# Reordering of matmul groups and Vector-engine holds in the feed-forward up and down stages, with one operand-tile offset changed

A Trainium2 kernel in Tile, reviewed for correctness before it was run.

## The reference

~~~python
import numpy as np
import jax
import jax.numpy as jnp
from jax import lax
D_MODEL = 1024
BATCH = 1
SEQ = 512
DEPTH = 1
D_RNN = 1344
RNN_BLOCKS = 16
RNN_BLOCK_W = D_RNN // RNN_BLOCKS
RNN_CONV_W = 4
LRU_C = 8.0
N_HEADS = 16
N_KV = 4
HEAD_DIM = 64
GROUP = N_HEADS // N_KV
CMP_LEN = 32
CMP_STRIDE = 16
CMP_HIDDEN = 128
SEL_LEN = 64
N_SELECT = 16
WINDOW = 512
Q_BLOCK = 64
D_FF = 3 * D_MODEL
FFN_CONV_W = 3
EPS = 1e-6
NEG = -1e30
FORCE = 1e6
kernel_name = 'hybrid_rglru_nsa_convffn'
def rms_norm(x, g):
    x32 = x.astype(jnp.float32)
    y = x32 * lax.rsqrt(jnp.mean(x32 * x32, axis=-1, keepdims=True) + EPS)
    return (y * g.astype(jnp.float32)).astype(x.dtype)
def causal_dwconv(x, w, b):
    k = w.shape[0]
    y = lax.conv_general_dilated(x, w[:, None, :].astype(x.dtype), window_strides=(1,),
                                 padding=[(k - 1, 0)], dimension_numbers=('NWC', 'WIO', 'NWC'),
                                 feature_group_count=x.shape[-1])
    return y + b.astype(x.dtype)
def masked_softmax(s, mask):
    p = jax.nn.softmax(jnp.where(mask, s, NEG), axis=-1)
    return p * mask
def rg_lru(x, w_a, b_a, w_x, b_x, lam):
    bsz, s, _ = x.shape
    xb = x.reshape(bsz, s, RNN_BLOCKS, RNN_BLOCK_W)
    r = jax.nn.sigmoid(jnp.einsum('bsnc,ncd->bsnd', xb, w_a).reshape(bsz, s, D_RNN) + b_a)
    i = jax.nn.sigmoid(jnp.einsum('bsnc,ncd->bsnd', xb, w_x).reshape(bsz, s, D_RNN) + b_x)
    log_a = LRU_C * r.astype(jnp.float32) * jax.nn.log_sigmoid(lam.astype(jnp.float32))
    a = jnp.exp(log_a)
    u = jnp.sqrt(-jnp.expm1(2.0 * log_a)) * (i * x).astype(jnp.float32)
    def combine(lhs, rhs):
        a1, b1 = lhs
        a2, b2 = rhs
        return a1 * a2, a2 * b1 + b2
    _, h = lax.associative_scan(combine, (a, u), axis=1)
    return h.astype(x.dtype)
def compress(kv, pe, w1, w2):
    bsz, s, g, hd = kv.shape
    nc = (s - CMP_LEN) // CMP_STRIDE + 1
    pos = np.arange(nc)[:, None] * CMP_STRIDE + np.arange(CMP_LEN)[None, :]
    blocks = kv[:, pos] + pe[None, None, :, None, :]
    blocks = blocks.transpose(0, 3, 1, 2, 4).reshape(bsz, g, nc, CMP_LEN * hd)
    return jax.nn.gelu(blocks @ w1) @ w2
def overlap_matrix(nc, ns):
    i = np.arange(nc)[:, None]
    j = np.arange(ns)[None, :]
    lo = np.maximum(i * CMP_STRIDE, j * SEL_LEN)
    hi = np.minimum(i * CMP_STRIDE + CMP_LEN, (j + 1) * SEL_LEN)
    return jnp.asarray(np.maximum(hi - lo, 0) / CMP_STRIDE, dtype=jnp.float32)
def nsa(q, kc, vc, ks, vs, kw, vw, gates, q_norm_g, k_cmp_norm_g, k_slc_norm_g, k_win_norm_g,
        cmp_pe_k, cmp_w1_k, cmp_w2_k, cmp_pe_v, cmp_w1_v, cmp_w2_v):
    bsz, s, _ = q.shape
    f32 = jnp.float32
    scale = HEAD_DIM ** -0.5
    def heads(t, n):
        return t.reshape(bsz, s, n, HEAD_DIM)
    qh = rms_norm(heads(q, N_HEADS), q_norm_g)
    qh = qh.reshape(bsz, s, N_KV, GROUP, HEAD_DIM).transpose(0, 2, 3, 1, 4)
    k_cmp = rms_norm(compress(heads(kc, N_KV), cmp_pe_k, cmp_w1_k, cmp_w2_k), k_cmp_norm_g)
    v_cmp = compress(heads(vc, N_KV), cmp_pe_v, cmp_w1_v, cmp_w2_v)
    nc = k_cmp.shape[2]
    ns = s // SEL_LEN
    k_slc = rms_norm(heads(ks, N_KV), k_slc_norm_g).transpose(0, 2, 1, 3).reshape(bsz, N_KV, ns, SEL_LEN, HEAD_DIM)
    v_slc = heads(vs, N_KV).transpose(0, 2, 1, 3).reshape(bsz, N_KV, ns, SEL_LEN, HEAD_DIM)
    pad = ((0, 0), (0, 0), (WINDOW, 0), (0, 0))
    k_win = jnp.pad(rms_norm(heads(kw, N_KV), k_win_norm_g).transpose(0, 2, 1, 3), pad)
    v_win = jnp.pad(heads(vw, N_KV).transpose(0, 2, 1, 3), pad)
    g = jax.nn.sigmoid(gates).reshape(bsz, s, N_KV, GROUP, 3).transpose(0, 2, 3, 1, 4)
    overlap = overlap_matrix(nc, ns)
    cmp_end = np.arange(nc) * CMP_STRIDE + CMP_LEN - 1
    n_top = min(N_SELECT, ns)
    gather = jax.vmap(jax.vmap(lambda blk, ix: blk[ix]))
    jb = jnp.arange(ns)
    def block(qi):
        st = qi * Q_BLOCK
        t = st + jnp.arange(Q_BLOCK)
        qb = lax.dynamic_slice_in_dim(qh, st, Q_BLOCK, axis=3)
        gb = lax.dynamic_slice_in_dim(g, st, Q_BLOCK, axis=3)
        sc = jnp.einsum('bgrqd,bgcd->bgrqc', qb, k_cmp).astype(f32) * scale
        p_cmp = masked_softmax(sc, cmp_end[None, :] <= t[:, None])
        o_cmp = jnp.einsum('bgrqc,bgcd->bgrqd', p_cmp.astype(v_cmp.dtype), v_cmp)
        imp = jnp.einsum('bgrqc,cn->bgqn', p_cmp, overlap)
        cur = t // SEL_LEN
        causal_b = jb[None, :] <= cur[:, None]
        forced = (jb[None, :] == 0) | (jb[None, :] == cur[:, None]) | (jb[None, :] == cur[:, None] - 1)
        rank = jnp.where(causal_b, jnp.where(forced, FORCE, imp), -FORCE)
        _, idx = lax.top_k(rank, n_top)
        kg = gather(k_slc, idx)
        vg = gather(v_slc, idx)
        kpos = idx[..., None] * SEL_LEN + jnp.arange(SEL_LEN)
        ok = (idx <= cur[:, None])[..., None] & (kpos <= t[:, None, None])
        sc = jnp.einsum('bgrqd,bgqnld->bgrqnl', qb, kg).astype(f32) * scale
        p = masked_softmax(sc.reshape(bsz, N_KV, GROUP, Q_BLOCK, n_top * SEL_LEN),
                           ok.reshape(bsz, N_KV, 1, Q_BLOCK, n_top * SEL_LEN))
        o_slc = jnp.einsum('bgrqm,bgqmd->bgrqd', p.astype(vg.dtype),
                           vg.reshape(bsz, N_KV, Q_BLOCK, n_top * SEL_LEN, HEAD_DIM))
        kwb = lax.dynamic_slice_in_dim(k_win, st, WINDOW + Q_BLOCK, axis=2)
        vwb = lax.dynamic_slice_in_dim(v_win, st, WINDOW + Q_BLOCK, axis=2)
        kp = st - WINDOW + jnp.arange(WINDOW + Q_BLOCK)
        okw = (kp[None, :] <= t[:, None]) & (kp[None, :] > t[:, None] - WINDOW) & (kp[None, :] >= 0)
        sc = jnp.einsum('bgrqd,bgkd->bgrqk', qb, kwb).astype(f32) * scale
        pw = masked_softmax(sc, okw)
        o_win = jnp.einsum('bgrqk,bgkd->bgrqd', pw.astype(vwb.dtype), vwb)
        return gb[..., 0:1] * o_cmp + gb[..., 1:2] * o_slc + gb[..., 2:3] * o_win
    out = lax.map(block, jnp.arange(s // Q_BLOCK))
    return out.transpose(1, 0, 4, 2, 3, 5).reshape(bsz, s, N_HEADS * HEAD_DIM)
def setup_inputs(seed: int = 0) -> dict:
    key = jax.random.key(seed)
    k = jax.random.split(key, 28)
    def nrm(kk, shape, scale):
        return jax.random.normal(kk, shape, jnp.float32) * scale
    d, hd = D_MODEL, HEAD_DIM
    n_in = 2 * D_RNN + N_HEADS * hd + 6 * N_KV * hd + 3 * N_HEADS + 2 * d
    u = jax.random.uniform(k[9], (D_RNN,), jnp.float32, 0.9, 0.999)
    sg = u ** (1.0 / LRU_C)
    lam = jnp.log(sg) - jnp.log1p(-sg)
    return {
        'x': nrm(k[0], (BATCH, SEQ, d), 1.0),
        'norm1_g': 1.0 + nrm(k[1], (d,), 0.02),
        'w_in': nrm(k[2], (d, n_in), d ** -0.5),
        'rnn_conv_w': nrm(k[3], (RNN_CONV_W, D_RNN), RNN_CONV_W ** -0.5),
        'rnn_conv_b': nrm(k[4], (D_RNN,), 0.02),
        'rg_w_a': nrm(k[5], (RNN_BLOCKS, RNN_BLOCK_W, RNN_BLOCK_W), RNN_BLOCK_W ** -0.5),
        'rg_b_a': nrm(k[6], (D_RNN,), 0.02),
        'rg_w_x': nrm(k[7], (RNN_BLOCKS, RNN_BLOCK_W, RNN_BLOCK_W), RNN_BLOCK_W ** -0.5),
        'rg_b_x': nrm(k[8], (D_RNN,), 0.02),
        'lru_lambda': lam,
        'w_rnn_out': nrm(k[10], (D_RNN, d), D_RNN ** -0.5),
        'q_norm_g': 1.0 + nrm(k[11], (hd,), 0.02),
        'k_cmp_norm_g': 1.0 + nrm(k[12], (hd,), 0.02),
        'k_slc_norm_g': 1.0 + nrm(k[13], (hd,), 0.02),
        'k_win_norm_g': 1.0 + nrm(k[14], (hd,), 0.02),
        'cmp_pe_k': nrm(k[15], (CMP_LEN, hd), 0.1),
        'cmp_w1_k': nrm(k[16], (CMP_LEN * hd, CMP_HIDDEN), (CMP_LEN * hd) ** -0.5),
        'cmp_w2_k': nrm(k[17], (CMP_HIDDEN, hd), CMP_HIDDEN ** -0.5),
        'cmp_pe_v': nrm(k[18], (CMP_LEN, hd), 0.1),
        'cmp_w1_v': nrm(k[19], (CMP_LEN * hd, CMP_HIDDEN), (CMP_LEN * hd) ** -0.5),
        'cmp_w2_v': nrm(k[20], (CMP_HIDDEN, hd), CMP_HIDDEN ** -0.5),
        'w_attn_out': nrm(k[21], (N_HEADS * hd, d), (N_HEADS * hd) ** -0.5),
        'w_out': nrm(k[22], (d, d), d ** -0.5),
        'norm2_g': 1.0 + nrm(k[23], (d,), 0.02),
        'w_up': nrm(k[24], (d, 2 * D_FF), d ** -0.5),
        'ffn_conv_w': nrm(k[25], (FFN_CONV_W, 2 * D_FF), FFN_CONV_W ** -0.5),
        'ffn_conv_b': nrm(k[26], (2 * D_FF,), 0.02),
        'w_down': nrm(k[27], (D_FF, d), D_FF ** -0.5),
    }
def reference(x, norm1_g, w_in, rnn_conv_w, rnn_conv_b, rg_w_a, rg_b_a, rg_w_x, rg_b_x, lru_lambda,
              w_rnn_out, q_norm_g, k_cmp_norm_g, k_slc_norm_g, k_win_norm_g, cmp_pe_k, cmp_w1_k, cmp_w2_k,
              cmp_pe_v, cmp_w1_v, cmp_w2_v, w_attn_out, w_out, norm2_g, w_up, ffn_conv_w, ffn_conv_b, w_down):
    kvw = N_KV * HEAD_DIM
    sizes = [D_RNN, D_RNN, N_HEADS * HEAD_DIM] + [kvw] * 6 + [3 * N_HEADS, D_MODEL, D_MODEL]
    splits = np.cumsum(sizes)[:-1].tolist()
    for _ in range(DEPTH):
        h = rms_norm(x, norm1_g)
        proj = h @ w_in
        (rx, rgate, q, kc, vc, ks, vs, kw, vw, nsa_g, mg_rnn, mg_attn) = jnp.split(proj, splits, axis=-1)
        hr = rg_lru(causal_dwconv(rx, rnn_conv_w, rnn_conv_b), rg_w_a, rg_b_a, rg_w_x, rg_b_x, lru_lambda)
        y_rnn = (hr * jax.nn.gelu(rgate)) @ w_rnn_out
        o = nsa(q, kc, vc, ks, vs, kw, vw, nsa_g, q_norm_g, k_cmp_norm_g, k_slc_norm_g, k_win_norm_g,
                cmp_pe_k, cmp_w1_k, cmp_w2_k, cmp_pe_v, cmp_w1_v, cmp_w2_v)
        y_attn = o @ w_attn_out
        x = x + (jax.nn.sigmoid(mg_rnn) * y_rnn + jax.nn.sigmoid(mg_attn) * y_attn) @ w_out
        up = causal_dwconv(rms_norm(x, norm2_g) @ w_up, ffn_conv_w, ffn_conv_b)
        gate, val = jnp.split(up, 2, axis=-1)
        x = x + (jax.nn.gelu(gate) * val) @ w_down
    return x
_drawn_inputs = setup_inputs
def setup_inputs(seed=0):
    import zlib
    import numpy as np
    out = dict(_drawn_inputs(seed))
    spreads = {}
    factors = {'norm1_g': 6.662,
     'rg_b_a': 24.75,
     'rg_b_x': 8.0,
     'q_norm_g': 8.0,
     'k_cmp_norm_g': 50.155,
     'k_slc_norm_g': 8.0,
     'k_win_norm_g': 8.0,
     'cmp_pe_k': 8.0,
     'cmp_pe_v': 27.536,
     'norm2_g': 15.532,
     'ffn_conv_b': 15.375,
     'rnn_conv_b': 3.635}
    for name, (base, spread) in spreads.items():
        noise = np.random.default_rng([zlib.crc32(name.encode()), seed]).standard_normal(out[name].shape)
        drawn = base * np.exp(spread * noise) if base else spread * noise
        out[name] = jnp.asarray(drawn.astype(out[name].dtype))
    for name, factor in factors.items():
        out[name] = (out[name] * factor).astype(out[name].dtype)
    return out
~~~

## The kernel before

This version passed the check below.

Parts that the change does not touch are left out, as marked.

~~~python
from contextlib import ExitStack, nullcontext
import numpy as np
import concourse.bass as bass
import concourse.tile as tile
from concourse import mybir
F32 = mybir.dt.float32
F32R = mybir.dt.float32r
I32 = mybir.dt.int32
AF = mybir.ActivationFunctionType
ALU = mybir.AluOpType
AX = mybir.AxisListType
PSUM = bass.MemoryType.PSUM
S = 512
D = 1024
D_RNN = 1344
D_FF = 3072
CH = 126
NCH = 11
NEG = -8e30
EPS = 1e-6
KO = D // 128
FC = D_FF // 128
P_G1, P_G2, P_KS, P_KW, P_KC, P_QG = 0, 8, 16, 17, 18, 19
P_CW, P_CB, P_BA, P_BX, P_LAM = 20, 64, 75, 86, 97
P_FW, P_FB = 108, 252
NP_ = 300
C_ID, C_ONE, C_MASK, C_CM, C_C01, C_BO, C_RM, C_HL = 0, 128, 256, 768, 896, 1024, 1026, 1030
NC_ = 1032
FILLS = [("q", 2), ("q", 3), ("qn", 1), ("k", 1), ("mga", 0), ("mga", 1), ("q", 4), ("q", 5), ("kf", 2), ("qn", 2),
         ("v", 1), ("mga", 2), ("q", 6), ("mga", 3), ("q", 7), ("qn", 3)]
FILLS += [("mga", 4), ("kf", 3)] + [("mga", c) for c in range(5, 8)] + [("mgr", c) for c in range(8)]
FILL_RATE = 1.8
PRO = 5
FILL_MORE = {(0, 0): 2, (0, 1): 1.5, (1, 5): 0.8, (4, 0): 0.8, (4, 1): 1.5, (4, 2): 1.2, (4, 3): 0.5, (7, 3): 1, (8, 0): 2, (12, 1): 2, (15, 1): 1}
FILL_CP = 1.2
LAG = 2
STEPS = (1, 1, 2, 2, 0, 0)
CMP_AT, CSTEP = 3, 4
# ... lines 39 to 41 left out
HPRI = 200
DVE_LO = (("q", 0), ("w1v", 0), ("w1v", 1))
NPL = 6
# ... lines 45 to 47 left out
SUM_AT, SUM_RATE = 20, ((43, 0.65), (54, 2.0), (80, 4.0), (97, 1.3), (108, 0.9), (110, 9.0), (999, 2.8))
WLEAD = 2
SKEW = {t: 4 if t == "t1" else 16 for t in ("t1", "t2", "t3", "t4", "b11", "b22", "b21")}
ACC1, ACC2 = (0, 1, 2, 5, 8, 11), (0, 1, 2, 5, 8)
EARLY = "mmSSSmmSSmmm"
RNN_STEPS = ("rx0 rx1 rx2 rx3 rg0 rx4 rx5 rg1 scan0 rgate0 rgate1 rg2 rgate2 rgate3 rx6 gelu0 rx7 rgate4 rgate5 rg3 "
             "scan1 rx8 rx9 rgate6 rx10 rgate7 gelu1 rgate8 rg4 rg5 scan2 rgate9 gelu2")
RNN_STEPS = [(s.rstrip("0123456789"), int(s.lstrip("abcdefghijklmnopqrstuvwxyz"))) for s in RNN_STEPS.split()]
MERGE = ("roa0 roa1 roa2 rob0 a0 a1 roa3 b0 b1 roa4 rob1 a2 b2 roa5 a3 b3 roa6 rob2 a4 b4 a5 b5 roa7 rob3 "
         "a6 b6 a7 b7").split()
def weight_plan():
# ... lines 59 to 73 left out
    p += [("wo", c, 1024) for c in range(8)]
    for j in range(NPL):
        p += [("up", j, 1024), ("up", FC + j, 1024)]
    p += [("u1", NPL, 1024), ("u2", NPL, 1024)]
    for j in range(NPL, FC):
        p += [("u1", j + 1, 1024), ("u2", j + 1, 1024)] * (j + 1 < FC) + [("u3", j, 1024), ("u4", j, 512)]
    for n in range(FC // 2):
# ... lines 81 to 84 left out
PLAN = weight_plan()
WIDX = {(n, c): i for i, (n, c, _) in enumerate(PLAN)}
# ... lines 87 to 94 left out
class Kern:
    def __init__(self, tc, nc, a, out):
# ... lines 97 to 102 left out
        self.sum_at = SUM_AT
        self.sum_done = NPL - 1
        self.rp2 = None
    def wtiles(self, rp=None, one=True):
        one = one and rp is not None
        raw = (rp or self.wp).tile([128, 1024], F32, name="wraw", bufs=1 if one else 2)
        hi = self.wp.tile([128, 1024], F32R, name="whi", bufs=3)
        lo = self.wp.tile([128, 1024], F32R, name="wlo", bufs=3)
        return raw, hi, lo
    def dtiles(self, i):
        if (i - WIDX[("d1", 0)]) % 4 == 3:
            return [self.fo.tile([128, 1024], F32R, name=t, tag=g) for t, g in (("whi", "t4h"), ("wlo", "t4l"))]
        return [self.wp.tile([128, 1024], F32R, name=t, bufs=3) for t in ("whi", "wlo")]
    def skewed(self, tag, name=None):
        o = SKEW[tag[:-1]]
        t = self.fo.tile([128, 1088], F32R, name=name or tag, tag=tag)
        return t[:, o:o + 1024].rearrange("p (k c) -> p k c", k=4)
    def dtile(self, n, shape, dtype, name, tags):
        if n % 3 == 0:
            return self.fd.tile(shape, dtype, name=name)
        return self.fo.tile(shape, dtype, name=name, tag=tags[n % 3 - 1])
    def _wprep(self, i, rp=None, pri=None):
        nc = self.nc
        name, c, n = PLAN[i]
        more = self.rp2 if rp is None and i % 2 else None
        if name == "w2":
            raw = self.ea.tile([128, n], F32, name="w2r")
            hi, lo = (self.wp.tile([128, 1024], F32R, name=t, bufs=3) for t in ("whi", "wlo"))
        elif name in ("d1", "d2", "d3", "d4"):
            m = c + FC // 2 * (name == "d4")
            if name in ("d1", "d4") and m:
                self.down_load(m + 2)
                with self.tc.issue_after(self.last_lo.ins):
                    self.down_sums(m)
            raw = self.dn_raw.pop((name, c))
# ... lines 138 to 152 left out
        for o, e, src in q:
            dma = nc.sync.dma_start(raw[:, o:e], src)
        while self.sum_at <= i and q:
            with self.tc.issue_after(dma.ins):
                next(self.sum_steps, None)
            self.sum_at += next(r for n, r in SUM_RATE if self.sum_at < n)
        with self.tc.high_priority(self.wpri if pri is None else pri):
            self.last_hi = nc.scalar.copy(hi[:, :n], raw[:, :n])
            if self.pool_lo and (name, c) not in DVE_LO or (name, c) == ("d4", 1):
                for o in range(0, n, 256):
                    e = slice(o, min(o + 256, n))
                    nc.gpsimd.tensor_sub(lo[:, e], raw[:, e], hi[:, e].bitcast(F32))
            else:
                e = 512 if name == "rob" else n
                held = (self.last_rk if name == "w1v" else
                        self.held_tap if name in ("d1", "d2") and c == 1 else
                        self.last_mix if name in ("d3", "d4") and c in (1, 2) else None)
                with self.tc.issue_after(held.ins) if held else nullcontext():
                    self.last_lo = nc.vector.tensor_sub(lo[:, :e], raw[:, :e], hi[:, :e].bitcast(F32))
                if (name, c) == ("d2", 1):
                    self.held_lo = self.last_lo
        if name == "rob":
            r = rows(NCH - 1)
            b = lambda x: x[:r, 512:].rearrange("p (m b c) -> p m b c", m=2, b=2)[:, :, 1]
            with self.tc.high_priority(HPRI):
                nc.vector.tensor_sub(b(hi), b(raw), b(hi).bitcast(F32))
        if name == "rg" and n == 1024:
            x = hi[:, 512:]
            with self.tc.high_priority(HPRI):
# ... lines 182 to 191 left out
    def mm3(self, ps, wt, cols, rhs, first, last, rows=128):
        nc = self.nc
        wh, wl = (w[:rows, cols] for w in wt)
        xh, xl = (x[:rows] for x in rhs)
        nc.tensor.matmul(ps, wh, xh, start=first, stop=False)
        nc.tensor.matmul(ps, wh, xl, start=False, stop=False)
        nc.tensor.matmul(ps, wl, xh, start=False, stop=last)
    def proj_g(self, name, c):
        wt = self.w(name, c)
        ps = self.mmps()
        for k in range(KO):
            self.mm3(ps, wt, slice(128 * k, 128 * k + 128), (self.xh[:, k], self.xl[:, k]), k == 0, k == KO - 1)
            yield
        return ps
    def mmps(self):
        if self.early is None:
            return self.ps.tile([128, S], F32, name="mm", bufs=self.mmb)
        tag = EARLY[self.early]
        self.early += 1
        return self.ps.tile([128, S], F32, name="em", tag={"m": "mm", "S": "S"}[tag], bufs={"m": 2, "S": 3}[tag])
# ... lines 212 to 226 left out
    def norm_in(self, k, x, gcol):
        nc = self.nc
        g = self.pp[:, gcol + k:gcol + k + 1]
        nc.scalar.activation(self.xh[:, k], x, AF.Copy, scale=g)
        return nc.vector.scalar_tensor_tensor(self.xl[:, k], x, g, self.xh[:, k].bitcast(F32), ALU.mult, ALU.subtract)
    def norm_sq(self, k, x, pool):
        nc = self.nc
        if k == 0:
            self.sqa = pool.tile([128, S], F32, name="sqa")
            nc.scalar.activation(self.sqa, x, AF.Square)
        else:
            sq = pool.tile([128, S], F32, name="sq", bufs=2)
            nc.scalar.activation(sq, x, AF.Square)
            nc.gpsimd.tensor_tensor(self.sqa, self.sqa, sq, ALU.add)
    def build(self):
        tc, nc, a = self.tc, self.nc, self.a
        tp = lambda name, **kw: tc.tile_pool(name=name, bufs=1, reuse_waits="tile", **kw)
        L = ExitStack()
        with L:
            L.enter_context(tp("rpad", side="right")).tile([128, 56], F32, name="rpad")
# ... lines 247 to 249 left out
            drp = self.drp = L.enter_context(tc.tile_pool(name="drp", bufs=1, space=bass.MemoryType.DRAM))
            self.mg = {}
            for n in ("mga", "mgr"):
                for c in range(8):
                    self.mg[n, c] = drp.tile([128, S], F32, name=f"{n}{c}")
            self.pp = self.cst.tile([128, NP_], F32, name="pp")
            self.cc = self.cst.tile([128, NC_], F32, name="cc")
            self.ones = self.cst.tile([128, 128], F32R, name="ones")
            self.rstd = self.cst.tile([128, S], F32, name="rstd")
            self.rstdt = self.cst.tile([128, 4], F32, name="rstdt")
            nc.scalar.dma_start(self.pp, a["pp"])
            self.ident = self.cc[:, C_ID:C_ID + 128]
            self.xh = xp.tile([128, KO, S], F32R, name="xh")
            self.xl = xp.tile([128, KO, S], F32R, name="xl")
            R2 = ExitStack()
            with R2:
                with tp("at") as self.at, ExitStack() as at_ps, tc.manual_schedule(engines={mybir.EngineType.PE}):
# ... lines 267 to 275 left out
                    self.ot = otp.tile([128, KO, S], F32, name="ot")
# ... lines 277 to 286 left out
                self.ma = mgp.tile([128, KO, S], F32, name="ma")
                PB = ExitStack()
# ... lines 289 to 292 left out
            with tp("hgp", side="right") as self.hgp:
# ... lines 294 to 298 left out
                with tp("mrg") as self.mr:
                    self.mh = self.mr.tile([128, KO, S], F32R, name="mh")
                    self.ml = self.mr.tile([128, KO, S], F32R, name="ml")
                    self.merge()
                    self.xn = mgp.tile([128, KO, S], F32, name="xn", tag="ma")
# ... lines 304 to 314 left out
    def norm1(self):
# ... lines 316 to 319 left out
        x = at.tile([128, KO, S], F32, name="x")
        msp = self.ps.tile([128, S], F32, name="msp", tag="O", bufs=1)
        warm = self.ea.tile([128, S], F32R, name="warm")
# ... lines 323 to 334 left out
        for j in range(4):
            for i in range(2):
                k = 2 * j + i
                raw, hi, lo = wt[i]
                self.split(hi[:, c[j]], lo[:, c[j]], raw[:, c[j]])
                xl = self.norm_in(k, x[:, k], P_G1)
                if i == 1:
                    for kk in (k - 1, k):
                        o = slice(128 * kk, 128 * kk + 128)
                        for n, (x2, y) in enumerate(((1, self.xh), (1, self.xl), (2, self.xh))):
                            for ps, w in zip(pss, wt):
                                nc.tensor.matmul(ps, w[x2][:, o], y[:, kk], start=(kk + n == 0),
                                                 stop=(kk == KO - 1 and n == 2))
                if k == KO - 1:
                    self._wprep(2, self.ea, 20)
                    nc.sync.dma_start(self.cc, a["cc"])
        self.wpos = 3
        sqa = at.tile([128, S], F32, name="sqa")
        for k in range(KO):
# ... lines 354 to 356 left out
            sq = sqa if k == 0 else at.tile([128, S], F32, name="sq", bufs=3)
            with self.tc.issue_after(self.last_hi.ins):
                nc.scalar.activation(sq, x[:, k], AF.Square)
            if k:
                with self.tc.issue_after(xl.ins):
                    nc.vector.tensor_tensor(sqa, sqa, sq, ALU.add)
        self.rstd2t = self.cst.tile([128, 4], F32, name="rstd2t")
        e = at.tile([128, 4, 128], F32, name="rse")
        def token_rstd():
# ... lines 366 to 369 left out
            m = at.tile([128, 4], F32, name="rsm")
            w = at.tile([128, 4], F32, name="rsw")
# ... lines 372 to 376 left out
        def row_rstd():
            pt = self.ps.tile([128, S], F32, name="T", bufs=2)
# ... lines 379 to 387 left out
    def before_heads(self, pss):
        nc, at = self.nc, self.at
        self.gkq = self.cst.tile([128, 3], F32, name="gkq")
        nc.vector.tensor_scalar(self.gkq, self.pp[:, P_KS:P_KS + 3], self.pp[:, P_QG:P_QG + 1], None, op0=ALU.mult)
        self.G = at.tile([128, 4, 48], F32, name="G")
# ... lines 393 to 417 left out
    def due(self, n):
        while self.queue and self.queue[0][0] <= 0 and (n or not self.queue[0][2]):
            n -= self.queue[0][2]
            self.queue.pop(0)[1]()
    def short_ps(self, shape):
        tag, n = ("S", 3) if self.gather else ("T", 2)
        return self.ps.tile(shape, F32, name="sp", tag=tag, bufs=n)
    def heads(self):
# ... lines 426 to 448 left out
        for h in range(16):
            nx = self.scores(h + 1) if h < 15 else iter(())
            at = self.attend(h, cur, mid)
            for step, ns in enumerate(STEPS):
                if step == (CSTEP if h else CSTEP + 1) and h % 4 == 0:
                    self.cmp_probs(h // 4)
                    fill(FILL_CP)
                if step == CMP_AT and h % 4 == 3 and h < 15:
                    cs = self.cmp_scores(h // 4 + 1)
                next(at, None)
# ... lines 459 to 466 left out
    def fills(self):
        nc = self.nc
        for kind, c in FILLS:
# ... lines 470 to 480 left out
            else:
                ps = yield from self.proj_g(kind, c)
                g = self.mgo.tile([128, S], F32, name="mgo", bufs=2)
# ... lines 484 to 488 left out
    def compress_in(self, kind, pss):
        nc, at = self.nc, self.ea
        f = at.tile([128, 4, 8, 35], F32, name="cf", bufs=1)
# ... lines 492 to 501 left out
        ch = at.tile([128, 2, 4, 8, 35], F32R, name="ch" + kind, tag="ch", bufs=2)
        flat = lambda t: t.rearrange("p g m q -> p (g m q)")
        setattr(self, "ch" + kind, ch)
        def rest():
            with nullcontext() if kind == "k" else self.tc.issue_after(self.last_sq.ins):
                nc.scalar.copy(flat(ch[:, 0]), flat(f))
            nc.vector.tensor_sub(flat(ch[:, 1]), flat(f), flat(ch[:, 0]).bitcast(F32))
# ... lines 509 to 512 left out
    def compress_hid(self, kind):
# ... lines 514 to 528 left out
        t = at.tile([128, 4, 34], F32, name="ct", bufs=2)
        nc.scalar.copy(t, ps[:, 1])
        nc.vector.tensor_add(t, t, ps[:, 0])
        b = at.tile([128, 1], F32, name="cb", bufs=2)
        nc.vector.tensor_copy(b, t[:, 0, 32:33])
        hid = at.tile([128, 4, 32], F32, name="hid" + kind)
        with self.tc.issue_after(self.last_rke.ins) if kind == "k" else nullcontext():
            nc.scalar.activation(hid, t[:, :, 0:32], AF.Gelu_apprx_tanh, bias=b)
        if kind == "k":
            self.hk = at.tile([128, 2, 128], F32R, name="hk")
            self.split(self.hk[:, 0], self.hk[:, 1], hid.rearrange("p g i -> p (g i)"))
        else:
            self.hv = [at.tile([128, 4, 4, 32], F32R, name=n) for n in ("hv", "hvl")]
# ... lines 542 to 545 left out
    def compress_out(self):
# ... lines 547 to 556 left out
        self.vc2 = keep.tile([128, 2, 4, 64], F32R, name="vc2")
# ... lines 558 to 561 left out
        kc = at.tile([128, 128], F32, name="kcn")
        k2 = at.tile([128, 128], F32, name="kc2")
        y = at.tile([128, 128], F32, name="kcy")
        t = at.tile([128, 128], F32, name="kct")
        nc.scalar.copy(kc, ps)
        nc.scalar.activation(k2, ps, AF.Square)
        self.kcs = keep.tile([128, 4, 2, 32], F32R, name="kcs")
        def rest():
            ms = self.ps.tile([128, 128], F32, name="T", bufs=2)
# ... lines 571 to 577 left out
    def head_ms(self, ps, dst):
        nc, at = self.nc, self.at
        sq = at.tile([128, S], F32, name="hsq", tag="scr", bufs=2)
# ... lines 581 to 589 left out
    def head_rms(self, dst, msb, n, post):
        nc, at = self.nc, self.at
        bc = lambda t: t.rearrange("p (t o) -> p t o", o=1).to_broadcast([128, 4, n])
        y = at.tile([128, 4, n], F32, name="rmy", bufs=2)
        t = at.tile([128, 4, n], F32, name="rmt", bufs=2)
# ... lines 595 to 598 left out
    def k_pair(self, p):
        nc, at = self.nc, self.at
        raws = []
        msb = at.tile([128, 4, 4], F32, name="kms", bufs=2)
        for x, name in enumerate(("ks", "kw")):
            ps = yield from self.proj_g(name, p)
            raw = at.tile([128, S], F32, name="kraw", bufs=2)
# ... lines 606 to 608 left out
        rk = at.tile([128, 4, 4], F32, name="rk", bufs=2)
# ... lines 610 to 617 left out
        def expand(x):
            es[x] = at.tile([128, 4, 2, 64], F32, name="rke", tag="scr", bufs=2)
# ... lines 620 to 627 left out
    def k_fin(self, g, x):
        nc, at = self.nc, self.at
        if x == 0:
            self.kfull[g] = tuple(at.tile([128, 2, S], F32R, name=n, bufs=2) for n in ("kh", "kl"))
# ... lines 632 to 640 left out
    def q_proj(self, c):
        nc, at = self.nc, self.at
        ps = yield from self.proj_g("q", c)
        if c % 2 == 0:
            self.qms[c // 2] = at.tile([128, 4, 4], F32, name="qms", bufs=2)
        self.head_ms(ps, self.qms[c // 2][:, :, 2 * (c % 2):2 * (c % 2) + 2])
        for g in range(2):
            q = at.tile([128, S], F32R, name="qs", bufs=8)
# ... lines 649 to 653 left out
    def q_norm(self, g):
        rq = self.at.tile([128, 4, 4], F32, name="rq", bufs=2)
        self.head_rms(rq, self.qms[g], 4, 0.125)
        self.rq[g] = rq
    def v_pair0(self):
        nc, at = self.nc, self.at
        n, kk = 304, 3
        pss = [self.ps.tile([128, n], F32, name="v0", tag=t, bufs=b) for t, b in (("S", 3), ("S", 3), ("O", 1), ("S", 3))]
# ... lines 662 to 682 left out
    def v_split(self, p, t, ps):
        nc = self.nc
        rs = self.rstdt[:, t:t + 1]
        v = self.at.tile([128, 4, 128], F32R, name="v", bufs=8)
# ... lines 687 to 690 left out
    def v_pair(self, p):
# ... lines 692 to 694 left out
        for t in range(4):
            ps = self.ps.tile([128, n], F32, name="mm", bufs=self.mmb)
# ... lines 697 to 706 left out
    def cmp_scores(self, g):
        nc, at = self.nc, self.at
        s = self.hd.tile([128, 4, 4, 32], F32, name="cs", bufs=1)
        lo = self.hd.tile([128, 4, 4, 32], F32, name="cl", bufs=1)
        for r2 in range(2):
            ps = self.ps.tile([128, 2, 4, 64], F32, name="S", bufs=3)
# ... lines 713 to 724 left out
        m = self.hd.tile([128, 16], F32, name="cmx", bufs=2)
        nc.vector.tensor_reduce(m, s3, axis=AX.X, op=ALU.max)
        b16 = lambda t: t.rearrange("p (a o) -> p a o", o=1).to_broadcast([128, 16, 32])
        rqt = self.hd.tile([128, 4, 4], F32, name="rqt", bufs=2)
# ... lines 729 to 732 left out
        sm = self.hd.tile([128, 16], F32, name="csm", bufs=2)
# ... lines 734 to 738 left out
        p = self.hd.tile([128, 4, 4, 32], F32, name="cl", bufs=1)
# ... lines 740 to 742 left out
    def cmp_probs(self, g):
        nc, at = self.nc, self.at
        p = self.cp
        T = self.ps.tile([128, S], F32, name="T", bufs=2)
        for t in range(4):
            nc.tensor.transpose(T[:, 128 * t:128 * t + 128], p[:, t].rearrange("p r i -> p (r i)"), self.ident)
        self.pc = [self.hd.tile([128, S], F32R, name=f"cp{r}", bufs=1) for r in range(2)]
# ... lines 750 to 755 left out
        self.vcp = self.hd.tile([128, 2, 128], F32R, name="vcp", bufs=1)
# ... lines 757 to 759 left out
    def scores(self, h):
# ... lines 761 to 766 left out
        mx = self.hd.tile([128, 2, 4], F32, name="mx", bufs=2)
        sm = self.hd.tile([128, 2, 4], F32, name="sm", bufs=2)
        bs = self.hd.tile([128, 2, 4], F32, name="bs", bufs=2)
        s = {}
        for i, xs in ((0, (0, 1)), (1, (0, 1)), (2, (0,)), (3, (0,)), (2, (1,)), (3, (1,))):
# ... lines 772 to 774 left out
            ps = self.ps.tile([128, len(xs), n], F32, name="S", bufs=3)
            nc.tensor.matmul(ps, qt, kh[:, xs[0]:xs[-1] + 1, 0:n], start=True, stop=False)
            nc.tensor.matmul(ps, qt, kl[:, xs[0]:xs[-1] + 1, 0:n], start=False, stop=True)
            for x in xs:
                s[i, x] = self.hd.tile([128, n], F32, name=f"s{i}", bufs=4)
# ... lines 780 to 794 left out
    def attend(self, h, s, mid):
        nc, at = self.nc, self.at
        g, p = h // 4, h // 8
        if h == 0:
            self.hd.tile([128, 48], F32, name="hpad")
        O = self.ps.tile([128, S], F32, name="O", bufs=1)
        first = [True]
        def pv(lhsT, rhs, q0, last=False):
            for n, r in enumerate(rhs):
                nc.tensor.matmul(O[:, q0:S], lhsT, r, start=first[0], stop=(last and n == len(rhs) - 1))
                first[0] = False
        pend = []
        for bank in ([(0, 0)], [(0, 1), (0, 3)], [(1, 1), (1, 3)], [(1, 0)], [(0, 2), (1, 2)]):
            T = self.ps.tile([128, S], F32, name="T", bufs=2)
# ... lines 809 to 813 left out
            th = self.hd.tile([128, S], F32R, name="pth", bufs=5)
            tl = self.hd.tile([128, S], F32R, name="ptl", bufs=5)
# ... lines 816 to 837 left out
        t = at.tile([128, S], F32, name="olo", tag="scr", bufs=2)
        nc.scalar.copy(t[0:64], O[64:128])
        nc.vector.tensor_tensor(self.ot[o, h // 2], O[0:64], t[0:64], ALU.add)
    def out_split(self, otl):
        self.oh = otl.tile([128, KO, S], F32R, name="oh")
        self.ol = otl.tile([128, KO, S], F32R, name="ol")
        for k in range(KO):
            self.split(self.oh[:, k], self.ol[:, k], self.ot[:, k])
    def renorm(self, k):
        nc = self.nc
        x = self.xr.tile([128, S], F32, name="xr", bufs=2)
# ... lines 849 to 851 left out
    def attn_out(self):
# ... lines 853 to 859 left out
        for m in range(8):
            wt = self.w("ao", m) if m else wt
            ps = self.ps.tile([128, S], F32, name="mm", bufs=self.mmb)
            for k in range(KO):
                self.mm3(ps, wt, slice(128 * k, 128 * k + 128), (oh[:, k], ol[:, k]), k == 0, k == KO - 1)
            if m < 4:
                self.renorm(2 * m)
                self.renorm(2 * m + 1)
            ins = nc.vector.tensor_mul(self.ma[:, m], ps, self.ma[:, m]).ins
            if m == 3:
                with self.tc.issue_after(ins):
                    self.c8 = self.lru_c8()
                    self.npw = self.cst.tile([128, 3 * FC + 8], F32, name="npw")
# ... lines 873 to 876 left out
    def tab(self, *args, **kw):
        with self.tc.issue_after(self.last_tab.ins):
            self.last_tab = self.nc.scalar.activation(*args, **kw)
    def lru_exp(self):
        lam = self.pp[:, P_LAM:P_LAM + NCH]
        self.lt = self.cst.tile([128, NCH], F32, name="lt")
        self.ly = self.cst.tile([128, NCH], F32, name="ly")
# ... lines 884 to 886 left out
    def lru_c8(self):
        nc = self.nc
        lam = self.pp[:, P_LAM:P_LAM + NCH]
        c8 = self.cst.tile([128, NCH], F32, name="c8")
        t, y = self.lt, self.ly
        s = self.cst.tile([128, NCH], F32, name="ls")
# ... lines 893 to 906 left out
    def rnn(self):
# ... lines 908 to 911 left out
        gs = {NCH - 1: self.hgp.tile([128, S], F32, name="g", tag=f"l{NCH - 1}")}
        def rx(c):
            ps = self.proj("rx", c)
            u = rn.tile([128, S + 32], F32, name="u", bufs=2)[:, 0:S + 3]
# ... lines 916 to 919 left out
            xc = rn.tile([128, S], F32, name="xc", bufs=6)
# ... lines 921 to 923 left out
            xch = rn.tile([128, S], F32R, name="xch", bufs=5)
            xcl = rn.tile([128, S], F32R, name="xcl", bufs=5)
            self.split(xch, xcl, xc)
            if (c ^ 1) < NCH:
                st[c ^ 1] = rn.tile([128, S], F32R, name="st", bufs=4)
# ... lines 929 to 932 left out
        def gates(t, xs):
# ... lines 934 to 937 left out
            for o in range(n)[::-1]:
                for gi in range(2):
                    pss[o, gi] = self.ps.tile([128, S], F32, name="mm", bufs=self.mmb)
                    b = gi * n + o
                    self.mm3(pss[o, gi], wt, slice(128 * b, 128 * b + 128), xs[o][1:], True, n == 1, rows(2 * t + o))
            for o in range(n)[::-1]:
# ... lines 944 to 949 left out
                r = rn.tile([128, S], F32, name="r", bufs=6)
                iv = self.hgp.tile([128, S], F32, name="iv", tag=f"h{c}")
# ... lines 952 to 956 left out
        def scan(batch):
            av = {}
            for c, r, iv in batch:
                av[c] = rn.tile([128, S], F32, name="a", bufs=4)
                self.tab(av[c], r, AF.Exp, scale=c8[:, c:c + 1])
                self.tab(r, r, AF.Tanh, scale=c8[:, c:c + 1])
                tm = rn.tile([128, S], F32, name="tm", bufs=2)
# ... lines 964 to 970 left out
        def rgate(c):
            ps = self.proj("rgate", c)
            gs[c] = self.hgp.tile([128, S], F32, name="g", tag=f"l{c}")
# ... lines 974 to 980 left out
        def gelu(cs):
            for c in cs:
                n = rows(c)
                self.tab(gs[c][:n], gs[c][:n], AF.Gelu_apprx_tanh)
                hg = rn.tile([128, S], F32, name="hg", bufs=2)
                nc.vector.tensor_mul(hg[:n], gs[c][:n], hc[c][:n])
                self.hgh[c] = self.hgp.tile([128, S], F32R, name="hgh", tag=f"h{c}")
                self.hgl[c] = self.hgp.tile([128, S], F32R, name="hgl", tag=f"l{c}")
                self.split(self.hgh[c][:n], self.hgl[c][:n], hg[:n])
                if c == NCH - 1:
                    self.hgb = self.hgp.tile([128, S], F32R, name="hgb")
# ... lines 992 to 1007 left out
    def merge(self):
        nc, mr = self.nc, self.mr
        sg, ps = {}, {}
        def part(m, w, cs):
            for i, c in enumerate(cs):
                self.mm3(ps[m], w, slice(128 * i, 128 * i + 128), (self.hgh[c], self.hgl[c]), c == 0, False, CH)
        def early(m):
            sg[m] = mr.tile([128, S], F32, name="sg", bufs=5)
# ... lines 1016 to 1018 left out
            ps[m] = self.ps.tile([128, S], F32, name="mm", bufs=self.mmb)
            part(m, w, range(8))
        for step in MERGE:
            kind, m = step[:-1], int(step[-1])
# ... lines 1023 to 1038 left out
    def w_out(self):
        nc, mr = self.nc, self.mr
        for m in range(8):
            wt = self.w("wo", m)
            ps = self.ps.tile([128, S], F32, name="mm", bufs=self.mmb)
            for k in range(KO):
                self.mm3(ps, wt, slice(128 * k, 128 * k + 128), (self.mh[:, k], self.ml[:, k]), k == 0, k == KO - 1)
            xr = mr.tile([128, S], F32, name="xr", bufs=2)
# ... lines 1047 to 1056 left out
        ms = self.ps.tile([128, S], F32, name="misc")[:, 0:8].rearrange("p (t c) -> p t c", t=4)
# ... lines 1058 to 1060 left out
        small = lambda n: mr.tile([128, 4], F32, name=n)
        m, y, w = small("rsm"), small("rsy"), small("rsw")
        e = mr.tile([128, 4, 128], F32, name="rse")
# ... lines 1064 to 1068 left out
        with self.tc.high_priority(HPRI):
            pt = self.ps.tile([128, S], F32, name="mm", bufs=self.mmb)
# ... lines 1071 to 1075 left out
    def sums(self):
        nc, a = self.nc, self.a
        self.ws = {}
        def first(j, h):
            if h == 0:
                self.ws[j] = self.drp.tile([128, 2048], F32, name=f"ws{j}")
            o = slice(64 * h, 64 * h + 64)
            nc.sync.dma_start(self.ws[j][o], a["wi"][j, o])
        def add(dst, src):
            nc.gpsimd.dma_start(dst, src, accum_op=ALU.add, max_dma_last_dim=8192)
        js = list(range(NPL, FC))
        for n in range(len(js) + 3):
            for h in range(2):
# ... lines 1089 to 1100 left out
        N = FC // 2
        for n in range(N + 2):
            if n < N:
                self.ds[n] = self.drp.tile([64, 2048], F32, name=f"dn{n}")
# ... lines 1105 to 1135 left out
    def down_sums(self, m):
        n, late = m % (FC // 2), m // (FC // 2)
        if late and n not in ACC2:
            g = self.dn_raw[("d3", n)]
            self.nc.vector.tensor_tensor(g[:, 0:512], g[:, 0:512], g[:, 512:], ALU.add)
        elif not late and n not in ACC1:
            g, s = self.dn_raw[("d1", n)], self.dn_raw[("d2", n)]
            self.nc.vector.tensor_tensor(s[:, 0:512], s[:, 0:512], g[:, 0:512], ALU.add)
    def ffn(self):
# ... lines 1145 to 1147 left out
        f = [ff.tile([128, 8, S], F32, name="f0")]
# ... lines 1149 to 1151 left out
        def conv(src, c, neg=False, after=None):
            tap = lambda j: npw[:, j * FC + c - FC:j * FC + c - FC + 1] if neg else pc(P_FW, j * nu + c)
            y = ff.tile([128, S], F32, name="y", bufs=4)
            nc.scalar.activation(y, src, AF.Identity, bias=pc(P_FB, c), scale=tap(2))
            for j in (1, 0):
                n = 2 - j
                with self.tc.issue_after(after) if after else nullcontext():
                    self.last_tap = nc.vector.scalar_tensor_tensor(y[:, n:], src[:, 0:S - n], tap(j), y[:, n:],
                                                                   ALU.mult, ALU.add)
# ... lines 1161 to 1170 left out
        SB = {}
        FO = ExitStack()
        tp = lambda name, **kw: self.tc.tile_pool(name=name, bufs=1, reuse_waits="tile", **kw)
        for _ in range(4):
            ff.tile([128, S], F32, name="y", bufs=4)
        fo = self.fo = FO.enter_context(tp("fo"))
        def op(name, src):
            SB[name] = [self.skewed(name + h) for h in ("h", "l")]
            self.split(*SB[name], src)
        def prep(x, tmp):
            for k in range(KO):
# ... lines 1182 to 1184 left out
            lo, hi = slice(0, 256), slice(256, 512)
            b11, b12, b21, b22 = x[:, 0:4, lo], x[:, 0:4, hi], x[:, 4:8, lo], x[:, 4:8, hi]
            t = lambda: tmp.tile([128, 4, 256], F32, name="t", bufs=3)
            op("b11", b11)
            t1 = t()
            nc.vector.tensor_sub(t1, b11, b12)
            yield
            op("t1", t1)
            t2 = t()
            nc.vector.scalar_tensor_tensor(t2, t1, -1.0, b22, ALU.mult, ALU.subtract)
            yield
            op("t2", t2)
            t3 = t()
            nc.vector.tensor_sub(t3, b22, b12)
            yield
            op("t3", t3)
            op("b22", b22)
            yield
            op("b21", b21)
            t4 = t()
            nc.vector.scalar_tensor_tensor(t4, t2, -1.0, b21, ALU.mult, ALU.subtract)
            yield
            op("t4", t4)
            yield
        def prod(ps, w, o, name, start=False):
            for k in range(4):
                c = slice(o + 128 * k, o + 128 * k + 128)
                xh, xl = (x[:, k] for x in SB[name])
                nc.tensor.matmul(ps, w[0][:, c], xh, start=start and k == 0, stop=False, skip_group_check=True)
                nc.tensor.matmul(ps, w[0][:, c], xl, start=False, stop=False, skip_group_check=True)
                nc.tensor.matmul(ps, w[1][:, c], xh, start=False, stop=(k == 3), skip_group_check=True)
        def seed(j):
            r0 = self.ps.tile([128, S], F32, name="mm", bufs=self.mmb)
            r1 = self.ps.tile([128, S], F32, name="mm", bufs=self.mmb)
            a, d, c, e = r0[:, 0:256], r0[:, 256:512], r1[:, 0:256], r1[:, 256:512]
            w = self.w("u1", j, WLEAD)
            prod(a, w, 0, "b11", True)
            prod(c, w, 512, "t2", True)
            w = self.w("u2", j, WLEAD)
            prod(d, w, 512, "t1")
            prod(e, w, 0, "t3")
            with self.tc.high_priority(HPRI):
                ad = fo.tile([128, S], F32, name="ad", bufs=2)
                ac = fo.tile([128, 256], F32, name="ac", bufs=2)
                nc.scalar.copy(ad, r0)
                nc.vector.tensor_tensor(ac, c, ad[:, 0:256], ALU.add)
                nc.vector.tensor_tensor(d, d, ac, ALU.add)
                nc.vector.tensor_tensor(c, e, ac, ALU.add)
                self.last_sum = nc.vector.tensor_tensor(e, c, ad[:, 256:512], ALU.add)
            return r0, r1
        def rest(j, r0, r1):
            w = self.w("u3", j, WLEAD)
            prod(r0[:, 256:512], w, 0, "b22")
            prod(r0[:, 0:256], w, 512, "b21")
            w = self.w("u4", j, WLEAD)
            prod(r1[:, 0:256], w, 0, "t4")
            for x in held:
                x(self.last_lo.ins)
            held.clear()
            yg = conv(r0, j)
            nc.scalar.activation(yg, yg, AF.Gelu_apprx_tanh)
            def value(after=None):
                with self.tc.high_priority(HPRI) if after else nullcontext():
                    y = conv(r1, FC + j, True, after)
                if after:
                    self.held_tap = self.last_tap
                    self.last_g = lambda: nc.vector.tensor_mul(fs(j), yg, y)
                else:
# ... lines 1253 to 1257 left out
        with tp("xt", side="right") as xt:
            x = xt.tile([128, KO, S], F32, name="xs")
            steps = prep(x, xt)
            for j in range(NPL):
                yg = plain(j)
                nc.scalar.activation(yg, yg, AF.Gelu_apprx_tanh)
# ... lines 1264 to 1268 left out
        f += [self.xp.tile([128, 8, S], F32, name="f" + t, tag=t) for t in ("xh", "xl")]
        self.dn_raw = {}
        with tp("fd", side="right") as fd:
            self.fd = self.rp2 = fd
            part = seed(NPL)
            for j in range(NPL, FC):
                nx = seed(j + 1) if j + 1 < FC else None
                if j == FC - 4:
# ... lines 1277 to 1280 left out
                    fd.tile([128, 44], F32, name="fdpad")
                elif nx is None:
                    self.down_load(1)
                rest(j, *part)
                part = nx
            self.down(fs, first)
        FO.close()
    def down_ops(self, n, fs):
        nc, v = self.nc, self.nc.vector
        k1, k2 = pair(n)
        f1, f2 = fs(k1), fs(k2)
        b11, b12, b22 = f1[:, 0:256], f1[:, 256:512], f2[:, 256:512]
        t = (self.fd.tile([128, 2, 256], F32, name="dt2") if n == 2 else
             self.dtile(n, [128, 2, 256], F32, "dt", ("t2l", "b22l")))
        h, l = (self.fd.tile([128, 4, 256], F32R, name=x) if n % 3 == 0 else self.skewed(y[n % 3 - 1], x)
                for x, y in (("dh", ("t1h", "b21h")), ("dl", ("t1l", "b21l"))))
        flat = lambda x: x.rearrange("p a c -> p (a c)")
        with self.tc.issue_after(self.held_tap.ins) if 3 < n < 6 else nullcontext():
            v.tensor_sub(t[:, 0], b11, b12)
            v.tensor_sub(t[:, 1], b22, b12)
        v.scalar_tensor_tensor(b12, t[:, 0], -1.0, b22, ALU.mult, ALU.subtract)
        with self.tc.issue_after(self.held_lo.ins) if n == 2 else nullcontext():
            self.split(flat(h[:, 0:2]), flat(l[:, 0:2]), f1)
            self.split(flat(h[:, 2:4]), flat(l[:, 2:4]), flat(t))
        return h, l
    def down_ops2(self, n, fs):
# ... lines 1307 to 1309 left out
        h, l = (self.fd.tile([128, 4, 256], F32R, name=x) if n % 3 == 0 else self.skewed(y[n % 3 - 1], x)
                for x, y in (("dh", ("t1h", "b21h")), ("dl", ("t1l", "b21l"))))
        flat = lambda x: x.rearrange("p a c -> p (a c)")
        with self.tc.issue_after(self.held_tap.ins):
            v.scalar_tensor_tensor(f1[:, 0:256], f1[:, 256:512], -1.0, f2[:, 0:256], ALU.mult, ALU.subtract)
        for x, y, z in ((flat(h[:, 0:2]), flat(l[:, 0:2]), f2), (h[:, 2], l[:, 2], f1[:, 0:256])):
            self.nc.scalar.copy(x, z)
            with self.tc.issue_after(self.last_mix.ins) if n == 2 else nullcontext():
                (self.nc.gpsimd if n == 1 else v).tensor_sub(y, z, x.bitcast(F32))
        return h, l
    def down(self, fs, first):
        nc, fo = self.nc, self.fo
        N, lo, hi = FC // 2, slice(0, 256), slice(256, 512)
        banks = [self.ps.tile([128, S], F32, name="mm", bufs=self.mmb) for _ in range(7)]
        banks.append(self.ps.tile([128, S], F32, name="misc"))
        r = [(banks[i], banks[j]) for i, j in ((0, 1), (2, 3), (4, 7), (5, 6))]
        self.down_load(2)
        X = {0: first, 1: self.down_ops(1, fs)}
        W = {}
        def mm(ps, w, o, x, i, start=False, stop=False):
            c = slice(o, o + 128)
            nc.tensor.matmul(ps, w[0][:, c], x[0][:, i], start=start, stop=False, skip_group_check=True)
            nc.tensor.matmul(ps, w[0][:, c], x[1][:, i], start=False, stop=False, skip_group_check=True)
            nc.tensor.matmul(ps, w[1][:, c], x[0][:, i], start=False, stop=stop, skip_group_check=True)
        def get1(n):
            if n not in X:
                X[n] = self.down_ops(n, fs)
            W[n] = self.w("d1", n, WLEAD), self.w("d2", n, WLEAD)
        def one(p, n, which="acde"):
            (w1, w2), x, (r0, r1), o = W[n], X[n], r[p], 128 * p
            last = n == N - 1
            for s in which:
                if s == "a":
                    mm(r0[:, lo], w1, o, x, 0, n == 0, last)
# ... lines 1344 to 1349 left out
        def mix(p):
            r0, r1 = r[p]
            a, d, c, e = r0[:, lo], r0[:, hi], r1[:, lo], r1[:, hi]
            with self.tc.high_priority(HPRI):
                ad = fo.tile([128, S], F32, name="ad", bufs=2)
                ac = fo.tile([128, 256], F32, name="ac", bufs=2)
                nc.scalar.copy(ad, r0)
                nc.vector.tensor_tensor(ac, c, ad[:, lo], ALU.add)
                nc.vector.tensor_tensor(d, d, ac, ALU.add)
                nc.vector.tensor_tensor(c, e, ac, ALU.add)
                self.last_mix = nc.vector.tensor_tensor(e, c, ad[:, hi], ALU.add)
        def get2(n):
            X[n] = self.down_ops2(n, fs)
            w4 = self.w("d4", n, WLEAD)
            W[n] = self.w("d3", n, WLEAD), w4
        def two(p, n, which="cda"):
            (w3, w4), x, (r0, r1), o = W[n], X[n], r[p], 128 * p
            last = n == N - 1
            for s in which:
                if s == "d":
                    mm(r0[:, hi], w3, o, x, 1, False, last)
# ... lines 1371 to 1374 left out
        def store(p, j, cs):
            m = p + 4 * j
            o = self.ff.tile([128, S], F32, name="y", bufs=4)
# ... lines 1378 to 1383 left out
        get1(0)
        for p, which in ((0, "ac"), (1, "ac"), (2, "c"), (0, "de"), (1, "de"), (2, "ade")):
            one(p, 0, which)
        get1(1)
        for p, n in ((0, 1), (1, 1), (3, 0), (2, 1), (3, 1)):
            one(p, n)
        for n in range(2, N):
            get1(n)
            if n == 2:
                with self.tc.issue_after(self.last_lo.ins):
                    self.last_f()
            elif n == 3:
                with self.tc.issue_after(self.last_lo.ins):
                    self.last_g()
            for p in range(4):
                one(p, n)
                if n == N - 1:
                    mix(p)
# ... lines 1402 to 1421 left out
def lay_out(i):
# ... lines 1423 to 1436 left out
    def gate_block(w, co, ci):
        z = np.zeros((128, 128), f)
        for n in range(16):
            a0, a1 = max(84 * n, chans[ci].start), min(84 * n + 84, chans[ci].stop)
            b0, b1 = max(84 * n, chans[co].start), min(84 * n + 84, chans[co].stop)
            if a0 < a1 and b0 < b1:
                z[a0 - chans[ci].start:a1 - chans[ci].start, b0 - chans[co].start:b1 - chans[co].start] = \
                    w[n, a0 - 84 * n:a1 - 84 * n, b0 - 84 * n:b1 - 84 * n]
# ... lines 1445 to 1447 left out
    W = np.zeros((len(PLAN), 128, 1024), f)
# ... lines 1449 to 1512 left out
    wa = np.zeros((FC, 2, 128, 4, 128), f)
    for j in range(NPL, FC):
        g, v = up(j), up(FC + j)
        w0[j] = np.stack([g[:, 0:4], v[:, 0:4], g[:, 4:8], g[:, 0:4]])
# ... lines 1517 to 1523 left out
    for col, n in ((P_KS, "k_slc_norm_g"), (P_KW, "k_win_norm_g"), (P_KC, "k_cmp_norm_g"), (P_QG, "q_norm_g")):
        pp[:, col] = np.tile(np.asarray(i[n]), 2)
# ... lines 1526 to 1562 left out
def kernel(**inputs):
# ... lines 1564 to 1567 left out
    aps = {k: nc.dram_tensor("in_" + k, v.shape, mybir.dt.from_np(v.dtype), kind="ExternalInput").ap()
           for k, v in arrays.items()}
    out = nc.dram_tensor("out_0", (128, KO, S), F32, kind="ExternalOutput").ap()
# ... lines 1571 to 1576 left out
~~~

## The change

The feed-forward stage uses a Strassen-like split into block products that share PSUM banks. The change retunes its schedule. `prod` can now issue part of its twelve matmuls, so `seed` puts a varying share of the `t3` product ahead of the `t1` product. The second round of down products runs its `ac` steps for two column blocks before their `de` steps, and (3, 0) moves behind (2, 1). The Vector work that prepares down operands is tied to other earlier instructions (`held_sum`, `pair_lo`), and the `b22` operand tiles start at another offset in their slots.

~~~diff
--- before.py
+++ after.py
@@ -46,9 +46,9 @@
     k = 8 * (n // 4) + n % 4
     return k, k + 4
 SUM_AT, SUM_RATE = 20, ((43, 0.65), (54, 2.0), (80, 4.0), (97, 1.3), (108, 0.9), (110, 9.0), (999, 2.8))
 WLEAD = 2
-SKEW = {t: 4 if t == "t1" else 16 for t in ("t1", "t2", "t3", "t4", "b11", "b22", "b21")}
+SKEW = {t: 4 if t in ("t1", "b22") else 16 for t in ("t1", "t2", "t3", "t4", "b11", "b22", "b21")}
 ACC1, ACC2 = (0, 1, 2, 5, 8, 11), (0, 1, 2, 5, 8)
 EARLY = "mmSSSmmSSmmm"
 RNN_STEPS = ("rx0 rx1 rx2 rx3 rg0 rx4 rx5 rg1 scan0 rgate0 rgate1 rg2 rgate2 rgate3 rx6 gelu0 rx7 rgate4 rgate5 rg3 "
              "scan1 rx8 rx9 rgate6 rx10 rgate7 gelu1 rgate8 rg4 rg5 scan2 rgate9 gelu2")
@@ -1205,33 +1205,36 @@
             nc.vector.scalar_tensor_tensor(t4, t2, -1.0, b21, ALU.mult, ALU.subtract)
             yield
             op("t4", t4)
             yield
-        def prod(ps, w, o, name, start=False):
-            for k in range(4):
+        def prod(ps, w, o, name, start=False, part=range(12)):
+            for i in part:
+                k, s = divmod(i, 3)
                 c = slice(o + 128 * k, o + 128 * k + 128)
-                xh, xl = (x[:, k] for x in SB[name])
-                nc.tensor.matmul(ps, w[0][:, c], xh, start=start and k == 0, stop=False, skip_group_check=True)
-                nc.tensor.matmul(ps, w[0][:, c], xl, start=False, stop=False, skip_group_check=True)
-                nc.tensor.matmul(ps, w[1][:, c], xh, start=False, stop=(k == 3), skip_group_check=True)
+                nc.tensor.matmul(ps, w[s // 2][:, c], SB[name][s % 2][:, k], start=start and i == 0, stop=(i == 11),
+                                 skip_group_check=True)
         def seed(j):
             r0 = self.ps.tile([128, S], F32, name="mm", bufs=self.mmb)
             r1 = self.ps.tile([128, S], F32, name="mm", bufs=self.mmb)
             a, d, c, e = r0[:, 0:256], r0[:, 256:512], r1[:, 0:256], r1[:, 256:512]
             w = self.w("u1", j, WLEAD)
             prod(a, w, 0, "b11", True)
             prod(c, w, 512, "t2", True)
             w = self.w("u2", j, WLEAD)
+            m = 4 * (j - NPL) % 9
+            prod(e, w, 0, "t3", part=range(m))
             prod(d, w, 512, "t1")
-            prod(e, w, 0, "t3")
+            prod(e, w, 0, "t3", part=range(m, 12))
             with self.tc.high_priority(HPRI):
                 ad = fo.tile([128, S], F32, name="ad", bufs=2)
                 ac = fo.tile([128, 256], F32, name="ac", bufs=2)
                 nc.scalar.copy(ad, r0)
                 nc.vector.tensor_tensor(ac, c, ad[:, 0:256], ALU.add)
                 nc.vector.tensor_tensor(d, d, ac, ALU.add)
                 nc.vector.tensor_tensor(c, e, ac, ALU.add)
                 self.last_sum = nc.vector.tensor_tensor(e, c, ad[:, 256:512], ALU.add)
+                if j == NPL + 4:
+                    self.held_sum = self.last_sum
             return r0, r1
         def rest(j, r0, r1):
             w = self.w("u3", j, WLEAD)
             prod(r0[:, 256:512], w, 0, "b22")
@@ -1294,9 +1297,10 @@
              self.dtile(n, [128, 2, 256], F32, "dt", ("t2l", "b22l")))
         h, l = (self.fd.tile([128, 4, 256], F32R, name=x) if n % 3 == 0 else self.skewed(y[n % 3 - 1], x)
                 for x, y in (("dh", ("t1h", "b21h")), ("dl", ("t1l", "b21l"))))
         flat = lambda x: x.rearrange("p a c -> p (a c)")
-        with self.tc.issue_after(self.held_tap.ins) if 3 < n < 6 else nullcontext():
+        hold = {2: "held_sum", 3: "held_sum", 4: "pair_lo", 5: "pair_lo"}.get(n)
+        with self.tc.issue_after(getattr(self, hold).ins) if hold else nullcontext():
             v.tensor_sub(t[:, 0], b11, b12)
             v.tensor_sub(t[:, 1], b22, b12)
         v.scalar_tensor_tensor(b12, t[:, 0], -1.0, b22, ALU.mult, ALU.subtract)
         with self.tc.issue_after(self.held_lo.ins) if n == 2 else nullcontext():
@@ -1309,9 +1313,9 @@
         f1, f2 = fs(k1), fs(k2)
         h, l = (self.fd.tile([128, 4, 256], F32R, name=x) if n % 3 == 0 else self.skewed(y[n % 3 - 1], x)
                 for x, y in (("dh", ("t1h", "b21h")), ("dl", ("t1l", "b21l"))))
         flat = lambda x: x.rearrange("p a c -> p (a c)")
-        with self.tc.issue_after(self.held_tap.ins):
+        with self.tc.issue_after(self.pair_lo.ins):
             v.scalar_tensor_tensor(f1[:, 0:256], f1[:, 256:512], -1.0, f2[:, 0:256], ALU.mult, ALU.subtract)
         for x, y, z in ((flat(h[:, 0:2]), flat(l[:, 0:2]), f2), (h[:, 2], l[:, 2], f1[:, 0:256])):
             self.nc.scalar.copy(x, z)
             with self.tc.issue_after(self.last_mix.ins) if n == 2 else nullcontext():
@@ -1384,13 +1388,15 @@
         get1(0)
         for p, which in ((0, "ac"), (1, "ac"), (2, "c"), (0, "de"), (1, "de"), (2, "ade")):
             one(p, 0, which)
         get1(1)
-        for p, n in ((0, 1), (1, 1), (3, 0), (2, 1), (3, 1)):
-            one(p, n)
+        for p, n, which in ((0, 1, "ac"), (1, 1, "ac"), (0, 1, "de"), (1, 1, "de"), (2, 1, "acde"), (3, 0, "acde"),
+                            (3, 1, "acde")):
+            one(p, n, which)
         for n in range(2, N):
             get1(n)
             if n == 2:
+                self.pair_lo = self.last_lo
                 with self.tc.issue_after(self.last_lo.ins):
                     self.last_f()
             elif n == 3:
                 with self.tc.issue_after(self.last_lo.ins):
~~~

## The check

The check is the build for the chip, then a run in the instruction-level simulator with its race detector on. The run must end, and the outputs must be finite and agree with the reference within bounds. The ways it can end:

A. it passes
B. a data race: two accesses to the same memory (SBUF, PSUM or DRAM) that nothing orders, a PSUM bank conflict among them
C. a semaphore race: a wait that different increments can meet, or an increment or clear that is not ordered with a wait and can change what the wait sees
D. deadlock or hang: instructions wait on each other for ever, whether the build finds the cycle, the simulator stops, or the run times out
E. NaN or inf turns up in an output or on the way
F. wrong values: finite, but they differ from the reference by more than the check allows
G. a read of memory that was never written or still holds another tile's data, or an access out of bounds
H. the build refuses the kernel: no space, an operand or instruction that the hardware rules do not allow, or a check of the builder such as low-precision accumulation
I. the chip stops the program with an error

## The review, before the run

**PSUM groups in `seed`.** `a` and `d` share bank r0, and `c` and `e` share r1. Only `prod(a, ..., True)` and `prod(c, ..., True)` start a group, and both are issued whole before any `d` or `e` matmul. The skill page "PSUM — Partial Sum Buffer" says a first matmul clears the written bits of its whole bank, so a start arriving after `e` had begun would lose sums. None does: `start=start and i == 0` is false for both `e` calls.

**The split of twelve.** `m = 4 * (j - NPL) % 9` parses as (4·(j−6)) mod 9. For j = 6..23 it gives 0, 4, 8, 3, 7, 2, 6, 1, 5, then the same again. `range(m)` and `range(m, 12)` cover 0..11 once each. m = 0 is an empty first call.

For `k, s = divmod(i, 3)`, s = 0, 1, 2 selects (w0, xh), (w0, xl), (w1, xh), the old three in the old order. `stop` falls at i = 11, the old last matmul. Each element's sum keeps its order, so the numerics are unchanged.

**Bank conflicts after `seed`.** The ACT copy `nc.scalar.copy(ad, r0)` may run while PE finishes `e`, but that is r0 against r1. The DVE read of `c` shares r1 with `e`. Every `e` matmul is traced before it, and Tile orders accesses to one bank of one tensor. With m ≤ 8 the last `e` matmul still follows `d`, as before.

**Order in `down`.** After `get1(1)` the list covers p = 0..3 for n = 1 exactly once per letter, and (3, 0) once. Blocks 0, 1 and 2 have finished n = 0 before their n = 1 steps. (3, 0) still precedes (3, 1), so block 3's starts come first in its banks.

**Weight slots.** Moving (3, 0) later holds W[0] longer. In plan order d1(0), d2(0) and d1(1) take the three `whi`/`wlo` slots, and d2(1), index 3, takes `t4h`/`t4l`. Assuming `w()` prepares `WLEAD` = 2 entries ahead, d1(2) and d2(2) need the slots of d1(0) and d2(0), so they wait for (3, 0). The steps now ahead of (3, 0) need only d1(1), d2(1) and X[1] (in `t1h`/`t1l`), so there is no cycle. The old order also read W[0] after `get1(1)`.

**Holds.** `held_sum` is set at j = 10, long before `down_ops(2)`. `pair_lo` is set at n == 2 after `get1(2)`; its uses are `down_ops(4)`, `down_ops(5)` and `down_ops2`, all later. n = 0 and n = 1 get no hold, so no attribute is missing.

Each edge runs from an earlier DVE instruction to a later one. With that lead `pair_lo` is the lo half of d2(3). It waits for the `t4l` slot, hence for (3, 1), and nothing there needs `down_ops(4)`. `last_f` was already queued behind the same instruction. These edges only add order; data dependencies stay with Tile.

**Dropping `held_tap` in `down_ops`.** The in-place writes to f1 are ordered by tile accesses: t reads `b12` before it is overwritten, and `down_ops2` overwrites f1 after the earlier split has read it. The hold was not carrying correctness.

**`SKEW` for `b22`.** Offset 4 gives columns 4..1027 of 1088: in bounds, 16 bytes, and the offset `t1` already uses. Writer and readers share the view from `skewed`. `dt` under tag `b22l` is not skewed and needs only 512 of the 1088 elements.

**Memory size and uninitialised reads.** No tile, tag or buffer count changes, and every product still reads a fully written operand.

Least trusted: the new `pair_lo` edges together with the later release of W[0], because part of `down_load` and the tail of `down` are not shown. A slot cycle there would appear at build time.

Chances: A 93%, B 1.5%, C 0.5%, D 2.5%, E 0.3%, F 1%, G 0.5%, H 0.6%, I 0.1%.

Forecast: A.

## The result

The version passed the check. It also gave the right result on a Trainium2 chip.

## Which parts matter

Each of these was run through the same check:

- the change without its part at lines 50 to 50 (from `SKEW = {t: 4 if t == "t1" else 16 for t in ("t1", "t2", "t3", "t4", "b`) of the kernel before: passed the check

## Why

The change alters issue order, holds and one offset. It holds because no reordering crosses a PSUM start, a weight slot or a name that must exist first.

**Starts in `seed`.** `a` and `d` share r0, and `c` and `e` share r1. Only `prod(a, w, 0, "b11", True)` and `prod(c, w, 512, "t2", True)` pass a start, and both are complete before any `d` or `e` matmul is issued. The Trainium skill, "PSUM — Partial Sum Buffer", says a first matmul clears the written bits of the whole bank on the quadrants it writes, while leaving the data. `start=start and i == 0` stays false in both `e` calls.

Had it been `start=i == 0`, the `e` call would clear the bits of `c`. The later `prod(r1[:, 0:256], w, 0, "t4")`, itself a start in that variant, would overwrite `c` instead of adding to it. That variant was not run.

**The split of twelve.** `m = 4 * (j - NPL) % 9` is (4·(j−6)) mod 9: 0, 4, 8, 3, 7, 2, 6, 1, 5, and again for the next nine trips. `range(m)` and `range(m, 12)` cover 0..11 once. `divmod(i, 3)` with `w[s // 2]` and `SB[name][s % 2]` gives the old three pairs in the old order, so each element adds its terms in the same sequence. With `w[s % 2]` in place of `w[s // 2]` the three pairs would be high with high, low with low, and high with high again; not run.

**Reads after the products.** At least four `e` matmuls still follow `d`, as m is at most 8. The copy of r0 and the Vector sums on r1 come after all of them in the code, and Tile orders accesses to one bank of one tensor.

**The new order in `down`.** The list covers n = 1 for all four blocks once per letter, and (3, 0) once. Blocks 0 to 2 finish n = 0 in the unchanged list before it, and (3, 0) still precedes (3, 1). In the lines shown the start depends on `n == 0`. If (3, 1) came first, the start of (3, 0) would clear its bits and lose sums; not run.

**Slots held longer.** (3, 0) reads W[0] and X[0] later than before. The steps now ahead of it read X[1], made at the head of `down`, and W[1], which `get1(1)` has already requested. Preparations for n = 2 may wait for the slots of W[0], but nothing before (3, 0) needs them. Operands for n = 3 come from `get1(3)`, after (3, 0) in the code. No cycle closes, and the build accepted it.

**Holds.** `held_sum` is set in `seed(10)`, before `down` runs. `pair_lo` is set at n == 2, before `down_ops(4)`, `down_ops(5)` and the calls of `down_ops2`. Set two trips later, it would be missing when `get1(4)` asks for it; not run. Each edge points back to an instruction traced earlier, and data dependencies remain with Tile.

**Offset of `b22`.** Offset 4 leaves columns 4..1027 of 1088, and writer and readers use the one view that `skewed` returns. The change without the `SKEW` line also passed, so the other edits do not depend on the offset for correctness.

**Not settled.** The product split, the `down` order and the holds were not run apart from each other. The runs show that the kernel passes with the holds as changed, not that they are needed. The exact preparation lead sits in lines left out.

## On a chip

Here the chip also gave the right result, so the question is closed for the run made. In general a simulator pass leaves real engine timing open: the Trainium skill, "PSUM — Partial Sum Buffer", says the hardware neither arbitrates nor stalls two engines on one bank and quadrant, so a missing order would depend on overlap. Nothing shown gives the chip's timing or says how many runs were made.

## The review in hindsight

The forecast was right. The deciding steps were the start check, "`start=start and i == 0` is false for both `e` calls", and the count of m for every trip with the remark that the two ranges cover 0..11 once. Together with the check of the three operand pairs they rule out the likeliest fault of such a split, a wrong sum with no error.

The walk through W[0] and the `pair_lo` edges closed the deadlock question as far as the code allows, and it marked the two-entry lead as an assumption. The finding that the `SKEW` line is harmless agrees with the run of the whole change, which contains it; the run without it shows that the other edits do not need it.

One small gap: the review follows the weights of n = 0 while (3, 0) is delayed, but not the operand tiles in X[0], which are held longer too. As far as the lines shown go, the same reasoning closes it, since `get1(3)` comes after (3, 0) in the code.

## What to carry to other kernels

When matmul groups that are open at once in one PSUM bank and quadrant are reordered or split, list every start and check that it still comes before all other matmuls of that use of the bank, because a start clears the written bits of the whole bank on the quadrants it writes. Count the split ranges for every trip and check that each term appears once, with the operand pair it had before. When a step moves later, follow the weight and operand slots it still holds, and check that nothing placed ahead of it needs those slots.
